# A change to a kernel

A Trainium2 kernel in raw Bass. Each change is traced through the code before it is run; then its result is given, and at the end why.

## The inputs

From the reference program:

~~~python
D_MODEL = 1024
BATCH = 1
SEQ = 256
DEPTH = 1
N_META = 16
NORM_EPS = 1e-6
HG_HEADS = 8
HG_DK = D_MODEL // HG_HEADS
HG_DV = D_MODEL // HG_HEADS
HG_WIDTH = HG_HEADS * HG_DK
HG_CHUNK = 16
MLA_HEADS = 8
QK_NOPE = 128
QK_ROPE = 64
V_HEAD = 128
Q_LORA = 256
KV_LORA = 256
ROPE_THETA = 10000.0
ATTN_BLOCK = 128
FFN_HIDDEN = ((8 * D_MODEL + 3 * 256 - 1) // (3 * 256)) * 256
IN_SIZES = (HG_WIDTH, HG_WIDTH, HG_WIDTH, HG_WIDTH,
            Q_LORA, KV_LORA, QK_ROPE,
            D_MODEL, D_MODEL)
IN_COLS = sum(IN_SIZES)
DEPTH_2 = 2
D_MIX = D_MODEL
D_CONV = D_MIX // 2
CONV_WIDTH = 31
N_HEADS = 8
HEAD_DIM = 64
D_ATTN = N_HEADS * HEAD_DIM
N_IDX_HEADS = 8
IDX_DIM = 64
TOPK_MAX = 256
Q_BLOCK = 64
POS_BLOCK = 128
LN_EPS = 1e-5
IDX_SCALE = IDX_DIM ** -0.5
IDX_W_SCALE = N_IDX_HEADS ** -0.5
DEEPNORM_ALPHA = (2.0 * DEPTH_2) ** 0.25
DEEPNORM_BETA = (8.0 * DEPTH_2) ** -0.25
D_IN = sum(IN_SIZES_2)
_drawn_inputs = setup_inputs
def setup_inputs(seed=0):
    out = dict(first_inputs(seed))
    for name, value in second_inputs(seed + 1).items():
        if name != "x":
            out[name + "_2"] = value
    return out
def setup_inputs(seed=0):
    import zlib
    import numpy as np
    out = dict(_drawn_inputs(seed))
    spreads = {}
    factors = {'b_gate': 6.228,
     'lb_logits': 2.87,
     'q_a_norm_g': 4.014,
     'kv_a_norm_g': 3.595,
     'ffn_post_g': 2.691,
     'conv_b_2': 8.0,
     'conv_ln_g_2': 8.0,
     'conv_ln_b_2': 8.0,
     'post_ln_g_2': 3.706,
     'post_ln_b_2': 4.009}
    for name, (base, spread) in spreads.items():
        noise = np.random.default_rng([zlib.crc32(name.encode()), seed]).standard_normal(out[name].shape)
        drawn = base * np.exp(spread * noise) if base else spread * noise
        out[name] = __import__('jax').numpy.asarray(drawn.astype(out[name].dtype))
    for name, factor in factors.items():
        out[name] = (out[name] * factor).astype(out[name].dtype)
    return out
~~~

## The kernel

This version passes the check below. Parts that the changes do not touch are left out, as marked.

~~~python
from contextlib import ExitStack
import numpy as np
import concourse.bass as bass
from concourse import mybir
F32 = mybir.dt.float32
F32R = mybir.dt.float32r
U32 = mybir.dt.uint32
ALU = mybir.AluOpType
ACT = mybir.ActivationFunctionType
P = 128
META = 16
SEQ = 256
L = META + SEQ
D = 1024
DC = D // P
HEADS = 8
EPS_RMS = 1e-6
EPS_LN = 1e-5
NEG = -3.0e38
BIG = 3.0e38
LORA = 256
NOPE, ROPE, VDIM = 128, 64, 128
MLA_SCALE = float(NOPE + ROPE) ** -0.5
FFN = 2816
FC = FFN // P
FFN_ITEMS = FFN // 256
LEVELS = 7
GATE_COL = 4 * D + 2 * LORA + ROPE
DEPTH2 = 2
CONV_C = 512
CC = CONV_C // P
TAPS = 31
HD = 64
TOPK = min(256, L // 4)
ROUNDS = -(-TOPK // 8)
IDX_SCALE = float(HD) ** -0.5
IDX_W_SCALE = float(HEADS) ** -0.5
ATT_SCALE = float(HD) ** -0.5
ALPHA = (2.0 * DEPTH2) ** 0.25
COL2 = dict(a=0, g=512, zc=1024, q=1536, k=2048, v=2560, za=3072, qi=3584, ki=4096)
KEY_CHUNKS = [(0, 128), (128, 128), (256, 16)]
CONST = {}
# ... lines 43 to 47 left out
N_CONST = _at
def shape_constants():
    c = np.zeros((P, N_CONST), np.float32)
    def put(name, a):
        at, n = CONST[name]
        c[:a.shape[0], at:at + n] = a
# ... lines 54 to 71 left out
    for name, first, rows in (("causal_m", 0, META), ("causal_0", META, P), ("causal_1", META + P, P)):
        n = CONST[name][1]
        mask = np.where(np.arange(n)[None, :] <= first + np.arange(rows)[:, None], 0.0, NEG).astype(np.float32)
        put(name, np.tile(mask, (P // rows, 1)))
    return c
VEC_LIST = [("mix_pre_g", 8), ("mix_post_g", 8), ("ffn_pre_g", 8), ("ffn_post_g", 8), ("b_gate", 16),
            ("lb_logits", 16), ("hg_norm_g", 1), ("q_a_norm_g", 2), ("kv_a_norm_g", 2),
            ("conv_b_2", 8), ("conv_ln_g_2", 8), ("conv_ln_b_2", 8), ("post_ln_g_2", 16), ("post_ln_b_2", 16)]
VEC = {}
# ... lines 81 to 84 left out
N_VEC = _at
TAP_COL = [N_VEC, N_VEC + TAPS * CC]
N_COLS = N_VEC + 2 * TAPS * CC
SLOTS = 3
ITEM_N = 2048
def items(name, n):
    return [(f"{name}{i}", 1) for i in range(n)]
STREAM = (items("c", 2) + [("kpe", 2)] + items("hg", 4) + items("wqb", 2) + items("wkvb", 2) + items("hg", 12)[4:]
# ... lines 93 to 100 left out
def pieces(item):
    if item.startswith("ffo"):
        return [(P, 0, 0, 6, P), (P, 6, 0, 5, P)]
    if item == "kpe":
        return [(2 * ROPE, 0, 0, DC, 2 * ROPE)]
    if item[2:] == "kw":
        return [(HD + HEADS, 0, 0, DC, HD + HEADS)]
    return [(2 * P, 0, 0, DC, P), (2 * P, 0, P, DC, P)]
PAIRS, PIECE_N = 4, DC * P
BY_DVE = 2
PIECES = [(n, m) for n, _ in STREAM if not n.startswith(("wqb", "wkvb")) for m in range(len(pieces(n)))]
SPLIT = {x: i for i, x in enumerate(PIECES)}
MLA_N = 2 * HEADS
DSA_TILES = 2 * HEADS
DSA_N = [DSA_TILES + 1, DSA_TILES]
DSA_LAG = 2
CLN_STEP = [10, 10]
FIRST_TREE = (15, 8, 4, 2, 1)
PLN_DVE = ["z0", "d0", "h1", "z1", "p1", "h2", "h3", "q1"]
# ... lines 120 to 122 left out
for _c in range(DC):
    PLN_DVE += [f"b{_c}"] + ([f"a{_c + 2}"] if _c + 2 < DC else [])
def pln(l, name):
    return l * len(PLN_DVE) + PLN_DVE.index(name) + 1
def part(name, c):
    return f"{name}{c // 2}", c % 2
def ffi_chunk(j, up):
    return f"ffi{j // 2 * 2 + up}", j % 2
Z_EARLY = 6
IDX_FIRST = [("q", 0), ("q", 1)]
IDX_FILL = [("q", 2), ("q", 3), ("k", 0), ("k", 1), ("k", 2), ("k", 3), ("v", 0), ("v", 1)]
ROPE_FILL = [("v", 2), ("v", 3), ("zc", 0), ("zc", 1), ("zc", 2), ("zc", 3), ("za", 0), ("za", 1)]
TAPS_AT_GATE = {1: 18, 2: 23}
TAPS_AT_ROPE = [36, 40, 44, 48, 52]
TAPS_AT_IDX = {s: 52 + 5 * (s // 2 + 1) for s in range(1, 16, 2)}
def z_chunks(l, s):
    n = DSA_N[l] + DSA_LAG + 1
    m = 8 - Z_EARLY
    return [("zc" if z < 4 else "za", z % 4) for z in range(Z_EARLY + s * m // n, Z_EARLY + (s + 1) * m // n)]
ORDER = [(n, i) for n, k in (("c0", 2), ("c1", 2), ("kpe", 1)) for i in range(k)]
# ... lines 143 to 147 left out
LEVEL_FILL = [part("gate", c) for c in range(4, 16)] + [part("hg", c) for c in range(24, 28)]
TURN_FILL = {2: (2,), 5: (3,)}
# ... lines 150 to 167 left out
CHUNK = {c: i for i, c in enumerate(ORDER)}
SLOT, USE, PREV = {}, {}, {}
# ... lines 170 to 177 left out
ENDS = {g: SPLIT[x] for x, g in CHUNK.items() if x in SPLIT}
BANK = [_g % 2 for _g in range(len(ORDER))]
# ... lines 180 to 182 left out
PS_AT = [0] * len(ORDER)
FFI_BANKS = (0, 1, 3, 4, 5, 6)
# ... lines 185 to 193 left out
BEFORE = [max([_p for _p in range(_g) if BANK[_p] == BANK[_g]], default=None) for _g in range(len(ORDER))]
OUT, _outs = [], dict(chunk_out=0, gated=0, h_mid=0, h_ready=0, state=0)
GATED = ["L0a0", "L0a1", "L1a0", "L1a1"] + [f"hgo{_j}" for _j in range(4)] + [f"ffi{2 * _j + 1}" for _j in range(FFN_ITEMS)]
# ... lines 197 to 204 left out
MLA_USED = dict(wqb0=("wqb", 9), wqb1=("wqb", 11), wkvb0=("wkvb", 12), wkvb1=("wkvb", 13))
def bass_blocks(nc, a, out):
    ctx = ExitStack()
    with ctx:
        def sb(name, shape, dt=F32):
            return ctx.enter_context(nc.sbuf_tensor(name, shape, dt))
        sems = {}
        def sem(name):
            if name not in sems:
                sems[name] = ctx.enter_context(nc.semaphore(name))
            return sems[name]
# ... lines 216 to 220 left out
        MEANS = (D, LORA, P, CONV_C)
        means = sb("means", [P, len(MEANS), P])
        meta_rows = sb("meta_rows", [P, P])
# ... lines 224 to 227 left out
        ZONE_A, ZONE_B = 10752, 13440
# ... lines 229 to 232 left out
        def in_zone(name, at, *shape):
            return nc.alloc_sbuf_tensor_at(name, [P, *shape], F32R, offset=zone_at + 4 * at)
        sq = sb("sq", [P, 2, L])
        nrm = sb("nrm", [P, 2, L])
        class Zone:
            def __init__(self, t, at=0):
                self.t, self.at = t, at
            def __call__(self, *shape):
                n = int(np.prod(shape))
                v = self.t[:, self.at:self.at + n]
                self.at += n
                if len(shape) == 2:
                    v = v.rearrange("p (a b) -> p a b", b=shape[1])
                if len(shape) == 3:
                    v = v.rearrange("p (a b c) -> p a b c", b=shape[1], c=shape[2])
                return v
        PS = ctx.enter_context(nc.psum_tensor("PS", [P, 8, 512], F32))
        def cst(name, rows=P):
            at, n = CONST[name]
            return const[0:rows, at:at + n]
        ident, rotm, cosT, sinT = cst("ident"), cst("rot"), cst("cos"), cst("sin")
        def vec(name, c):
            return cols[:, VEC[name] + c:VEC[name] + c + 1]
# ... lines 256 to 313 left out
        zT = ycat
        z_sq = Zone(zoneB, 4 * L + 3 * HEADS * HD)(DC, L)
        meta_taps = [u_t[:, :, :].rearrange("p a b -> p (a b)")[:, i * META * TAPS:(i + 1) * META * TAPS]
                     .rearrange("p (t j) -> p t j", j=TAPS) for i in range(2)]
        vT2 = keep[:, 0:4 * L].rearrange("p (c t) -> p c t", c=4)
        assert z.at <= 13440, z.at
        out_tok = zoneA[:, 0:2 * D].rearrange("p (t d) -> p t d", t=2)
        x_tok = zoneB[:, 8992:8992 + 2 * D].rearrange("p (t d) -> p t d", t=2)
        m_tok = zoneB[:, 8992 + 2 * D:8992 + 4 * D].rearrange("p (t d) -> p t d", t=2)
        x_nrm = zoneB[:, 4224:4224 + 3 * D].rearrange("p (t d) -> p t d", t=3)
        x_sums, x_rs = small[:, 48:51], small[:, 52:55]
        last_mean, last_sq, last_inv = small[:, 56:58], small[:, 58:60], small[:, 60:62]
        g_rows, b_rows = u_t[:, :, :].rearrange("p a b -> p (a b)")[:, 0:D], keep[:, 0:D]
        BLOCKS = [(t, half) for half in range(2) for t in range(2)]
        def block_at(t, half):
            return PS[:, 4 + 2 * t + half, :]
        def slot(name):
            return ring[:, SLOT[name], :]
        def w_ready(eng, name):
            eng.wait_ge(sem(f"slot{SLOT[name]}_full"), USE[name])
        def piece_views(i):
            name, m = PIECES[i]
            width, row, col, rows, n = pieces(name)[m]
            src = slot(name)[:, row * width:(row + rows) * width].rearrange("p (k n) -> p k n", n=width)[:, :, col:col + n]
            return (src,) + tuple(w[:, i % PAIRS, 0:n * rows].rearrange("p (k n) -> p k n", n=n) for w in (w_hi, w_lo))
        def out_of_psum(eng, name, m=0):
            by, count = OUT[CHUNK[name, m]]
            eng.wait_ge(sem(by), count)
        def tap_weight(l, j, c):
            return cols[:, TAP_COL[l] + CC * j + c:TAP_COL[l] + CC * j + c + 1]
        Q_TILES = [(META, P, META + P), (META + P, P, L)]
        MLA_STEPS = [(h, *t) for h in range(HEADS) for t in Q_TILES]
        TURN_BANKS = (6, 7, 2, 3)
        def dsa_step(i):
            t, h = divmod(i, HEADS)
            return t, h, (2 + t) * P, (META, META + P, 0)[t], (META + P, L, META)[t]
        CAUSAL = {0: "causal_m", META: "causal_0", META + P: "causal_1"}
        block = ctx.enter_context(nc.Block())
        @block.sync
        def _(sp):
            x2 = a["x"][0].rearrange("(t p) d -> p t d", p=P)
            sp.dma_start(x_tok[:, 0, :], x2[:, 0, :]).then_inc(sem("x0_in"), 16)
            sp.dma_start(const[:, 0:2 * P], a["constants"][:, 0:2 * P]).then_inc(sem("const_in"), 16)
            def free(name):
                before = PREV[name]
                if before in MLA_USED:
                    sp.wait_ge(sem("chunk_done"), CHUNK[MLA_USED[before]] + 1)
                elif before is not None:
                    sp.wait_ge(sem("w_lo"), SPLIT[before, len(pieces(before)) - 1] + 1)
            def full(name, ins):
                ins.then_inc(sem(f"slot{SLOT[name]}_full"), 16)
            def kview(w):
                return w.rearrange("(k p) n -> p k n", p=P)
            def load(name, w, n):
                k = w.shape[1]
                free(name)
                full(name, sp.dma_start(slot(name)[:, 0:k * n].rearrange("p (k n) -> p k n", k=k), w))
            w_in = kview(a["w_in"][0])
            def load_cols(name, w, count, c0=0, first=0):
                for i in range(first, count):
                    load(f"{name}{i}", w[:, :, c0 + i * 256:c0 + (i + 1) * 256], 256)
            load_cols("c", w_in, 2, 4 * D)
            sp.dma_start(m_tok[0:META, 1, :], a["meta_tokens_2"]).then_inc(sem("late_in"), 16)
            sp.dma_start(cols[:, N_VEC:N_COLS], a["columns"][:, N_VEC:N_COLS]).then_inc(sem("late_in"), 16)
            sp.dma_start(const[:, 2 * P:N_CONST], a["constants"][:, 2 * P:N_CONST]).then_inc(sem("late_in"), 16)
            def load_twice(name, w, n, cols_):
                free(name)
                dst = slot(name)[:, 0:DC * (n + 64)].rearrange("p (k n) -> p k n", k=DC)
                full(name, sp.dma_start(dst[:, :, 0:64], w[:, :, cols_:cols_ + 64]))
                full(name, sp.dma_start(dst[:, :, 64:64 + n], w[:, :, cols_:cols_ + n]))
# ... lines 384 to 401 left out
            for l in range(DEPTH2):
                w2 = kview(a["w_in_2"][l])
                for half in range(2):
                    for n in ("g", "a"):
                        load_cols(f"L{l}{n}", w2, half + 1, COL2[n], first=half)
                load(f"L{l}kw", w2[:, :, COL2["ki"]:COL2["ki"] + HD + HEADS], HD + HEADS)
                for n in ("qi", "q", "k", "v", "zc", "za"):
                    load_cols(f"L{l}{n}", w2, 2, COL2[n])
                load_cols(f"L{l}wo", kview(a["w_out_2"][l]), 4)
            sp.wait_ge(sem("first_taps"), CC)
            sp.wait_ge(sem("chunk_done"), CHUNK[f"L{DEPTH2 - 1}vt", 2] + 1)
            for dst, name in ((g_rows, "post_ln_g_2"), (b_rows, "post_ln_b_2")):
                row = a[name][DEPTH2 - 1]
                sp.dma_start(dst, bass.AP(tensor=row.tensor, offset=row.offset, ap=[[0, P], [1, D]]))\
                    .then_inc(sem("rows_in"), 16)
            for i, (t, half) in enumerate(BLOCKS):
                    sp.wait_ge(sem("out_ready"), i + 1)
                    cols_ = slice(half * 512, half * 512 + 512)
                    sp.dma_start(out[0, t * P:(t + 1) * P, cols_], out_tok[:, t, cols_]).then_inc(sem("stored"), 16)
            sp.wait_ge(sem("stored"), 4 * 16)
        @block.tensor
        def _(pe):
            mm = nc.tensor.matmul
            def bank_free(g):
                if BEFORE[g] is not None:
                    by, count = OUT[BEFORE[g]]
                    pe.wait_ge(sem(by), count)
            def done(ins):
                ins.then_inc(sem("chunk_done"), 1)
            def linear(g, lhs, rhs, n, k=DC, rows=P, ready=None):
                bank_free(g)
                for i in range(k):
                    if ready:
                        ready(i)
                    last = mm(PS[0:rows, BANK[g], 0:n], lhs(i), rhs(i), start=(i == 0), stop=(i == k - 1))
                done(last)
            def split_ready(i):
                pe.wait_ge(sem("w_lo"), i + 1)
            def three(out_, hi_w, lo_w, hi_x, lo_x, start, stop):
                mm(out_, hi_w, hi_x, start=start, stop=False)
                mm(out_, hi_w, lo_x, start=False, stop=False)
                return mm(out_, lo_w, hi_x, start=False, stop=stop)
            def chunk(name, m, x, t0=0, ready=None, free=None):
                g = CHUNK[name, m]
                split_ready(SPLIT[name, m])
                if free:
                    pe.wait_ge(*free)
                else:
                    bank_free(g)
                _, hi_w, lo_w = piece_views(SPLIT[name, m])
                hi_x, lo_x = x
                n = hi_x.shape[2] - t0
                rows = hi_w.shape[2]
                for i in range(DC):
                    if ready:
                        ready(i)
                    last = three(PS[0:rows, BANK[g], PS_AT[g]:PS_AT[g] + n], hi_w[:, i, :], lo_w[:, i, :],
                                 hi_x[:, i, t0:], lo_x[:, i, t0:], i == 0, i == DC - 1)
                done(last)
            def chunks_together(names, x, t0, ready, tail=2):
                hi_x, lo_x = x
                n = hi_x.shape[2] - t0
# ... lines 464 to 470 left out
                def step(side, i):
                    out_, hi_w, lo_w = side
                    return three(out_, hi_w[:, i, :], lo_w[:, i, :], hi_x[:, i, t0:], lo_x[:, i, t0:],
                                 i == 0, i == DC - 1)
# ... lines 475 to 483 left out
            def x_ready(tag):
                return lambda i: pe.wait_ge(sem(f"lo_{tag}"), i + 1)
            def mean_of(dim):
                return means[:, MEANS.index(dim), :]
            def norm_step(tag, c, count, bank, n, dim=D, first=0):
                pe.wait_ge(sem(f"sq_{tag}"), first + c + 1)
                mm(PS[:, bank, 0:n], mean_of(dim), sq[:, (first + c) % 2, 0:n], start=(c == 0),
                   stop=(c == count - 1)).then_inc(sem(f"sum_{tag}"), 1)
            def norm_sum(tag, count, bank, n, dim=D):
                for c in range(count):
                    norm_step(tag, c, count, bank, n, dim)
            def linear_norm(tag, chunks, n):
                for chunk in chunks:
                    chunk()
                pe.wait_ge(sem(f"sum_{tag}"), DC - 2)
                mm(PS[:, 2, 0:n], mean_of(D), nrm[:, 0, 0:n], start=True, stop=False)
                pe.wait_ge(sem(f"sq_{tag}"), DC)
                mm(PS[:, 2, 0:n], mean_of(D), sq[:, (DC - 1) % 2, 0:n], start=False, stop=True)\
                    .then_inc(sem(f"sum_{tag}"), 1)
            X = (x_hi, x_lo)
            pe.wait_ge(sem("const_in"), 16)
            for c in range(DC):
# ... lines 506 to 514 left out
                last.then_inc(sem("x_turned"), 1)
            pe.wait_ge(sem("means"), len(MEANS))
            for c in range(4):
                chunk(*part("c", c), X, ready=x_ready("pre") if c == 0 else None)
            chunk("kpe", 0, X)
            def turn_x(c):
                g = CHUNK["start", 1 + c]
                bank_free(g)
                b = PS[:, BANK[g], :]
                nc.tensor.transpose(b[:, 0:META], m_tok[0:META, 0, c * P:(c + 1) * P], ident[0:META, 0:META])
                for t in range(2):
                    last_ = nc.tensor.transpose(b[:, META + t * P:META + (t + 1) * P],
                                                x_tok[:, t, c * P:(c + 1) * P], ident)
                done(last_)
# ... lines 529 to 541 left out
            for h in range(HEADS):
                if h % 4 == 0:
                    w_ready(pe, f"wqb{h // 4}")
                linear(CHUNK["wqb", h], lambda i: wq[h // 4][:, i, h % 4, 0:NOPE], lambda i: c_nrm[:, i, META:L], SEQ,
                       k=2, ready=lambda i: pe.wait_ge(sem("c_nrm"), i + 1))
            for hp in range(HEADS // 2):
                g = CHUNK["wqb", HEADS + hp]
# ... lines 549 to 555 left out
            def rope(tag, i, src, bank):
                if i >= 2:
                    pe.wait_ge(sem(f"{tag}_roped"), i - 1)
                rows, n = src.shape
                mm(PS[0:rows, bank + i % 2, 0:n], rotm[0:rows, 0:rows], src, start=True, stop=True)\
                    .then_inc(sem(f"{tag}_rope"), 1)
            wkv = [slot(f"wkvb{i}").rearrange("p (k h c) -> p k h c", k=2, h=4) for i in range(2)]
            for h in range(HEADS):
                if h % 4 == 0:
                    w_ready(pe, f"wkvb{h // 4}")
                linear(CHUNK["wkvb", h], lambda i: wkv[h // 4][:, i, h % 4, 0:NOPE], lambda i: c_nrm[:, 2 + i, :], L,
                       k=2, ready=lambda i: pe.wait_ge(sem("c_nrm"), 2 + i + 1))
                if h >= 3:
                    out_of_psum(pe, "wqb", 11)
# ... lines 570 to 574 left out
            def attention_step(i, tag, steps, s_mm, o_mm, p_buf, pt_buf, probs, lag, o_banks):
# ... lines 576 to 591 left out
                if 0 <= j < n:
                    h, q0, nq, nk = steps[j]
                    pe.wait_ge(sem(f"{tag}_pt_out"), j + 1)
                    if j >= len(o_banks):
                        pe.wait_ge(sem(f"{tag}_o_out"), j + 1 - len(o_banks))
                    used = -(-nk // P)
                    for x in range(used):
# ... lines 599 to 601 left out
            def mla_scores(step, b):
                h, q0, nq, nk = step
                mm(b[:, 0:nk], qn[:, h, q0 - META:q0 - META + nq], kn[:, h, 0:nk], start=True, stop=False)
                return mm(b[:, 0:nk], qpe[:, h // 2, q0 - META:q0 - META + nq], kpr[:, h % 2, 0:nk], start=False, stop=True)
            def mla_out(h, x, nq, b, p_t, ends):
                return mm(b[:, 0:nq], vM[:, x, h * VDIM:(h + 1) * VDIM], p_t, **ends)
# ... lines 608 to 654 left out
            def head_sums(pair):
                pe.wait_ge(sem("sq_hg"), 2 * pair + 2)
                pe.wait_ge(sem("state"), HEADS)
                mm(PS[:, 2 + pair, :], mean_of(P), o_sq[:, 2 * pair:2 * pair + 2, :].rearrange("p a b -> p (a b)"),
                   start=True, stop=True).then_inc(sem("sum_hg"), 1)
            pe.wait_ge(sem("mla_o_out"), MLA_N)
            for h in range(HEADS):
# ... lines 662 to 688 left out
            pe.wait_ge(sem("sq_fpre"), DC)
            mm(PS[:, 2, 0:SEQ], mean_of(D), f_sq[:, DC - 1, :], start=False, stop=True).then_inc(sem("sum_fpre"), 1)
            for c in range(3, 4 * FFN_ITEMS):
                chunk(*part("ffi", c), X, META)
# ... lines 693 to 712 left out
            for l in range(DEPTH2):
                T = f"L{l}"
# ... lines 715 to 760 left out
                def dsa_attention(i):
                    A = f"{T}att"
# ... lines 763 to 833 left out
                chunks_together([part(f"{T}wo", c) for c in range(2)], X, q_from, x_ready(f"{T}y"))
                pe.wait_ge(sem("pln_z"), pln(l, "z0"))
                mm(PS[:, 2, 0:L - q_from], mean_of(P), zT[:, 0, q_from:L], start=True, stop=True).then_inc(sem("pln_sum"), 1)
                if l == DEPTH2 - 1:
                    break
# ... lines 839 to 841 left out
                for z, name, bank in ((nrm[:, 0, 0:n], "p6", 5), (nrm[:, 1, 0:n], "q6", 6)):
                    pe.wait_ge(sem("pln_z"), pln(l, name))
                    mm(PS[:, bank, 0:n], mean_of(D), z, start=True, stop=False)
                pe.wait_ge(sem("pln_z"), pln(l, "z7"))
                mm(PS[:, 5, 0:n], mean_of(D), zT[:, DC - 1, q_from:L], start=False, stop=True).then_inc(sem("pln_sum"), 1)
                pe.wait_ge(sem("pln_sq"), DC * l + DC)
                mm(PS[:, 6, 0:n], mean_of(D), z_sq[:, DC - 1, q_from:L], start=False, stop=True).then_inc(sem("pln_sum"), 1)
            def turn_out(c):
                pe.wait_ge(sem("z_gained"), c + 1)
                for t in range(2):
                    last_ = nc.tensor.transpose(block_at(t, c // 4)[:, c % 4 * P:c % 4 * P + P],
                                                hT[:, c, META + t * P:META + (t + 1) * P], ident)
                last_.then_inc(sem("out_turned"), 1)
            def column_sums(z, end):
                for t in range(2):
                    at = 2 * P + 2 * end + t
                    mm(PS[:, 3, at:at + 1], nrm[:, end, t * P:(t + 1) * P], mean_of(D)[:, 0:1], start=True, stop=False)
                    last_ = mm(PS[:, 3, at:at + 1], z[:, DC - 1, META + t * P:META + (t + 1) * P], mean_of(D)[:, 0:1],
                               start=False, stop=True)
                last_.then_inc(sem("column_sums"), 1)
            for c in range(2, DC):
                chunk(*part(f"{T}wo", c), X, META)
                turn_out(c - 2)
            turn_out(DC - 2)
            pe.wait_ge(sem("pln_z"), pln(DEPTH2 - 1, "z7"))
            column_sums(zT, 0)
            pe.wait_ge(sem("pln_sq"), DC * DEPTH2)
            column_sums(z_sq, 1)
            turn_out(DC - 1)
        @block.gpsimd
        def _(pool):
            sub = nc.gpsimd.tensor_tensor
            def lo_piece(i):
                src, hi_w, lo_w = piece_views(i)
                if i < BY_DVE:
                    pool.wait_ge(sem("first_w_hi"), i + 1)
                else:
                    pool.wait_ge(sem("w_hi"), i - BY_DVE + 1)
                sub(lo_w, src, hi_w, ALU.subtract).then_inc(sem("w_lo"), 1)
            def lo_items(first, last):
                for i in range(SPLIT[first, 0], SPLIT[last, len(pieces(last)) - 1] + 1):
                    lo_piece(i)
            def lo_x(tag, c, dst, src, hi_):
                pool.wait_ge(sem(f"hi_{tag}"), c + 1)
                sub(dst, src, hi_, ALU.subtract).then_inc(sem(f"lo_{tag}"), 1)
            def first_taps(l, c):
                u = upad[:, c, 0:META + TAPS - 1]
# ... lines 889 to 897 left out
                for i, half in enumerate(FIRST_TREE):
                    pool.wait_ge(sem("first_tap"), (len(FIRST_TREE) + 1) * c + i + 1)
                    sub(taps[:, :, 0:half], taps[:, :, 0:half], taps[:, :, n - half:n], ALU.add)\
                        .then_inc(sem("first_tap"), 1)
                    n -= half
                pool.wait_ge(sem("first_tap"), (len(FIRST_TREE) + 1) * (c + 1))
                bias = vec("conv_b_2", 4 * l + c).rearrange("p (t o) -> p t o", o=1).to_broadcast([P, META, 1])
                sub(acc[:, c, 0:META].rearrange("p (t o) -> p t o", o=1), taps[:, :, 0:1], bias, ALU.add)\
# ... lines 906 to 944 left out
            for l in range(DEPTH2):
                T = f"L{l}"
# ... lines 947 to 966 left out
        def _(act):
            af = nc.scalar.activation
            def take(name, m, dst, f=ACT.Copy, rows=P, c0=0, n=L, view=None, count=True, ahead=True, **kw):
                g = CHUNK[name, m]
                act.wait_ge(sem("chunk_done"), g + 1)
                src = PS[0:rows, BANK[g], PS_AT[g] + c0:PS_AT[g] + c0 + n]
                ins = af(dst, view(src) if view else src, f, **kw)
                if count:
                    ins.then_inc(sem("chunk_out"), 1)
                    if g in ENDS and ahead:
                        round_piece(ENDS[g] + PAIRS)
            def round_after(name, m):
                g = CHUNK[name, m]
                act.wait_ge(sem("chunk_done"), g + 1)
                round_piece(ENDS[g] + PAIRS)
            def round_piece(i):
                if i < len(PIECES):
                    src, hi_w, _ = piece_views(i)
                    w_ready(act, PIECES[i][0])
                    af(hi_w, src, ACT.Copy).then_inc(sem("w_hi"), 1)
            def warm(f):
                act.wait_ge(sem("small"), 1)
                af(small[:, 4:5], small[:, 0:1], f)
            def split(tag, c, dst, src, ready):
                act.wait_ge(*ready)
                af(dst, src, ACT.Copy).then_inc(sem(f"hi_{tag}"), 1)
            def squares(tag, c, src, wait, n, added=False):
                wait()
                if c >= 2:
                    act.wait_ge(sem(f"sum_{tag}"), max(c - 2, 1) if added else c - 1)
                af(sq[:, c % 2, 0:n], src, ACT.Square).then_inc(sem(f"sq_{tag}"), 1)
            def std(tag, sums, bank, eps, dst, guard=None):
                act.wait_ge(sem(f"sum_{tag}"), sums)
                act.wait_ge(sem("small"), 1)
                if guard:
                    act.wait_ge(*guard)
                af(dst, PS[:, bank, 0:dst.shape[1]], ACT.Sqrt, bias=eps).then_inc(sem(f"std_{tag}"), 1)
# ... lines 1004 to 1016 left out
            for half in range(2):
                cols_ = slice(512 * half, 512 * half + 512)
                af(x_nrm[:, 0, cols_], x_tok[:, 0, cols_], ACT.Copy, scale=x_rs[:, 0:1]).then_inc(sem(f"x_nrm{half}"), 1)
            act.wait_ge(sem("cols_in"), 16)
            for c in range(DC):
# ... lines 1022 to 1028 left out
            for tag, first in (("cq", 0), ("ckv", 2)):
                for c in range(2):
                    def ready():
                        out_of_psum(act, *part("c", first + c))
                        if tag == "ckv":
                            act.wait_ge(sem("sum_cq"), 2)
# ... lines 1035 to 1067 left out
                def exp():
                    h, q0, nq, nk = steps[i]
                    act.wait_ge(sem(f"{tag}_masked"), i + 1)
                    if i > lag:
                        act.wait_ge(sem(f"{tag}_pt"), i - lag)
                    af(p_buf[0:nq, i % (lag + 1), 0:nk], s_buf[0:nq, i % 2, 0:nk], ACT.Exp, scale=-1.0,
                       bias=r_buf[0:nq, i % 8, 0:1], accum_out=r_buf[0:nq, i % 8, 1:2])\
                        .then_inc(sem(f"{tag}_exp"), 1)
# ... lines 1076 to 1103 left out
            def take_gate(c):
                take(*part("gate", c), gates[:, c, :], ACT.Sigmoid, n=SEQ, bias=vec("b_gate", c))
# ... lines 1106 to 1125 left out
            def take_hg(c):
                take(*part("hg", 24 + c), hg[:, c, :], ACT.Silu, n=SEQ)
# ... lines 1128 to 1196 left out
            for l in range(DEPTH2):
                T = f"L{l}"
                q_from = 0 if l == 0 else META
                n_q = L - q_from
                def take_acc(pair):
                    act.wait_ge(sem(f"{T}tap"), 2 * TAPS * (pair + 1))
                    af(acc[:, 2 * pair:2 * pair + 2, META:L], PS[:, 6 + pair, :].rearrange("p (c t) -> p c t", c=2),
                       ACT.Copy).then_inc(sem("acc_out"), 1)
# ... lines 1205 to 1218 left out
                def take_proj(n, m):
                    dst = dict(q=q2[:, m, q_from:L], k=k2[:, m, :], v=vT2[:, m, :], zc=szc[:, m, q_from:L],
                               za=sza[:, m, q_from:L])[n]
                    take(*part(f"{T}{n}", m), dst, n=L if n in ("k", "v") else n_q)
# ... lines 1223 to 1246 left out
                def dsa_attention(i):
                    A = f"{T}att"
# ... lines 1249 to 1293 left out
                    act.wait_ge(sem("pln_z"), pln(l, f"z{c}" if c else "d0"))
# ... lines 1295 to 1301 left out
                    act.wait_ge(sem("last_var"), 1)
# ... lines 1303 to 1307 left out
                act.wait_ge(sem("pln_z"), pln(l, "var"))
                af(sq[:, 1, 0:n_q], sq[:, 1, 0:n_q], ACT.Sqrt, bias=eps_ln).then_inc(sem("std_pln"), 1)
                for c in range(DC):
                    act.wait_ge(sem("pln_z"), pln(l, f"b{c}"))
# ... lines 1312 to 1315 left out
        def _(dve):
            v = nc.vector
            order = [0]
            def link(ins):
                order[0] += 1
                ins.then_inc(sem("dve_order"), 1)
                dve.wait_ge(sem("dve_order"), order[0])
# ... lines 1323 to 1356 left out
            def rstd(tag, count, buf):
                dve.wait_ge(sem(f"std_{tag}"), count)
                link(v.reciprocal(buf, buf))
            def add_squares(tag, total=nrm[:, 0, 0:SEQ], square=lambda c: sq[:, c % 2, 0:SEQ]):
                for c in range(1, DC - 1):
                    dve.wait_ge(sem(f"sq_{tag}"), c + 1)
                    if c > 1:
                        dve.wait_ge(sem(f"sum_{tag}"), c - 1)
                    v.tensor_tensor(total, total if c > 1 else square(0), square(c), ALU.add).then_inc(sem(f"sum_{tag}"), 1)
            def split(tag, dst, src):
                v.tensor_copy(dst, src).then_inc(sem(f"hi_{tag}"), 1)
# ... lines 1368 to 1412 left out
            def forget(h):
                v.tensor_scalar(hf[:, h, :], hf[:, h, :], oml[:, h:h + 1], lb[:, h:h + 1], ALU.mult, ALU.add)\
                    .then_inc(sem("f_ready"), 1)
# ... lines 1416 to 1441 left out
            for lv in range(LEVELS + 1):
                for half in range(2):
# ... lines 1444 to 1460 left out
                    B = 1 << (lv - 1)
# ... lines 1462 to 1491 left out
            def gate_mla(c):
                out_of_psum(dve, *part("mlo", c))
                v.tensor_tensor(y_mla[:, c, :], y_mla[:, c, :], gates[:, DC + c, :], ALU.mult)\
                    .then_inc(sem("b_gated"), 1)
# ... lines 1496 to 1517 left out
            rstd("post", 1, nrm[:, 0, 0:SEQ])
            def add_normed(name, gain, by, then=None):
                for c in range(DC + 1):
                    if c < DC:
# ... lines 1522 to 1525 left out
                                               op0=ALU.mult, op1=ALU.mult).then_inc(sem("dve_order"), 1)
                    if c:
                        g = CHUNK[name(c - 1)]
                        y = PS[:, BANK[g], PS_AT[g]:PS_AT[g] + SEQ]
                        dve.wait_ge(sem("dve_order"), order[0] - (c < DC))
                        v.tensor_tensor(hT[:, c - 1, META:L], hT[:, c - 1, META:L], y, ALU.add).then_inc(sem(by), 1)
                    if c > 1 and then:
                        then(c - 2)
                if then:
                    then(DC - 1)
            def low(c):
                if c % 2 == 0:
                    dve.wait_ge(sem("hi_fpre"), c + 1)
                    v.scalar_tensor_tensor(out=x_lo[:, c, META:L], in0=hT[:, c, META:L], scalar=vec("ffn_pre_g", c),
                                           in1=x_hi[:, c, META:L], op0=ALU.mult, op1=ALU.subtract)\
                        .then_inc(sem("lo_fpre"), 1)
# ... lines 1542 to 1544 left out
            def scaled(j, up_):
                g = CHUNK[ffi_chunk(j, up_)]
                y = PS[:, BANK[g], 0:SEQ]
                dve.wait_ge(sem("chunk_done"), g + 1)
                return y, v.tensor_tensor(y, y, nrm[:, 1, 0:SEQ], ALU.mult)
# ... lines 1550 to 1565 left out
            for l in range(DEPTH2):
                T = f"L{l}"
                q_from = 0 if l == 0 else META
                n_all = L - q_from
                def taps(first, last):
                    for i in range(first, last):
                        pair, j, c = i // (2 * TAPS), i % (2 * TAPS) // 2, i // (2 * TAPS) * 2 + i % 2
                        w, total = tap_weight(l, j, c), PS[:, 6 + pair, i % 2 * SEQ:i % 2 * SEQ + SEQ]
                        if j == 0:
                            ins = v.tensor_scalar(total, upad[:, c, META:L], w, vec("conv_b_2", 4 * l + c), ALU.mult, ALU.add)
                        else:
                            dve.wait_ge(sem(f"{T}tap"), i - 1)
                            ins = v.scalar_tensor_tensor(out=total, in0=upad[:, c, META + j:j + L], scalar=w, in1=total,
                                                         op0=ALU.mult, op1=ALU.add)
                        ins.then_inc(sem(f"{T}tap"), 1)
                def gate_u(c):
                    out_of_psum(dve, *part(f"{T}g", c))
                    g = CHUNK[part(f"{T}a", c)]
                    dve.wait_ge(sem("chunk_done"), g + 1)
                    v.tensor_tensor(upad[:, c, TAPS - 1:TAPS - 1 + L], PS[:, BANK[g], 0:L], gsig[:, c, :], ALU.mult)\
                        .then_inc(sem("gated"), 1)
                    dve.wait_ge(sem("gated"), OUT[g][1])
# ... lines 1588 to 1603 left out
                for s in range(16):
# ... lines 1605 to 1610 left out
                    v.scalar_tensor_tensor(out=total if h < HEADS - 1 else score[:, t, 0:nk], in0=relu[:, s % 2, 0:nk],
                                           scalar=idx_w[:, t, h:h + 1], in1=cst(CAUSAL[q0]) if h == 0 else total,
                                           op0=ALU.mult, op1=ALU.add).then_inc(sem("score"), 1)
                    if s in TAPS_AT_IDX:
                        taps(at, TAPS_AT_IDX[s])
# ... lines 1616 to 1641 left out
                def centre(tag, count, src, bank_):
                    dve.wait_ge(sem(f"{tag}_mean"), 1)
                    for c in range(count):
                        v.tensor_tensor(src(c), src(c), PS[:, bank_, 0:n_all], ALU.subtract).then_inc(sem(f"{tag}_centred"), 1)
                def scale(tag, count, src):
                    rstd(tag, 1, nrm[:, 0, 0:n_all])
                    dve.wait_ge(sem(f"sq_{tag}"), count)
                    for c in range(count):
                        v.tensor_tensor(src(c), src(c), nrm[:, 0, 0:n_all], ALU.mult).then_inc(sem(f"{tag}_scaled"), 1)
                def normed(t):
                    link(v.reciprocal(at2_sum[:, HEADS * t:HEADS * t + HEADS], at2_sum[:, HEADS * t:HEADS * t + HEADS]))
                    dve.wait_ge(sem(f"{T}att_o"), HEADS * t + HEADS)
                    inv = at2_sum[:, HEADS * t:HEADS * t + HEADS].rearrange("p (h o) -> p h o", o=1)
                    v.tensor_tensor(o_tok[:, t, :].rearrange("p (h d) -> p h d", h=HEADS),
                                    PS[:, 6, :].rearrange("p (h d) -> p h d", h=HEADS),
                                    inv.to_broadcast([P, HEADS, HD]), ALU.mult).then_inc(sem("att_o_out"), 1)
                for s in range(DSA_N[l] + DSA_LAG + 1):
                    A = f"{T}att"
# ... lines 1660 to 1668 left out
                    if s == DSA_N[0]:
                        dve.wait_ge(sem(f"{A}_exp"), DSA_N[l])
                        if l == 0:
                            last = DSA_TILES
                            p = at2_p[:, last % (DSA_LAG + 1), 0:META]
                            link(v.reciprocal(at2_sum[:, last:last + 1], at2_sum[:, last:last + 1]))
                            v.tensor_scalar(p, p, at2_sum[:, last:last + 1], None, ALU.mult).then_inc(sem("meta_p"), 1)
                    if s in (HEADS + DSA_LAG, DSA_TILES + DSA_LAG):
                        dve.wait_ge(sem(f"{A}_exp"), s - DSA_LAG)
# ... lines 1678 to 1704 left out
                def after(name):
                    dve.wait_ge(sem("pln_z"), pln(l, name))
                def step(name, ins):
                    steps.append(name)
                    ins.then_inc(sem("pln_z"), 1)
                def residual(c):
                    step(f"h{c}", v.scalar_tensor_tensor(out=z[c], in0=h[c], scalar=ALPHA, in1=shift,
                                                         op0=ALU.mult, op1=ALU.subtract))
                def shifted(c):
                    dve.wait_ge(sem("chunk_done"), CHUNK[part(f"{T}wo", c)] + 1)
                    after(f"h{c}")
                    step(f"z{c}", v.tensor_tensor(z[c], z[c], y[c], ALU.add))
                steps = []
                dve.wait_ge(sem("chunk_done"), CHUNK[part(f"{T}wo", 0)] + 1)
                step("z0", v.scalar_tensor_tensor(out=z[0], in0=h[0], scalar=ALPHA, in1=y[0], op0=ALU.mult, op1=ALU.add))
                dve.wait_ge(sem("pln_sum"), 3 * l + 1)
# ... lines 1721 to 1727 left out
                dve.wait_ge(sem("pln_sq"), DC * l + 2)
                step("q1", v.tensor_tensor(q_sum, z_sq[:, 0, q_from:L], z_sq[:, 1, q_from:L], ALU.add))
                for c in range(2, DC - 1):
                    end = c == DC - 2
                    shifted(c)
                    after(f"z{c}")
                    step(f"p{c}", v.tensor_tensor(nrm[:, 0, 0:n] if end else z_sum, z_sum, z[c], ALU.add))
                    if c + 2 < DC:
                        residual(c + 2)
                    dve.wait_ge(sem("pln_sq"), DC * l + c + 1)
                    after(f"q{c - 1}")
                    step(f"q{c}", v.tensor_tensor(nrm[:, 1, 0:n] if end else q_sum, q_sum, z_sq[:, c, q_from:L], ALU.add))
                shifted(DC - 1)
                if l == DEPTH2 - 1:
                    assert steps == PLN_DVE[:len(steps)] and steps[-1] == "z7"
                    break
                def centred(c):
                    step(f"a{c}", v.tensor_tensor(z[c], z[c], mean, ALU.subtract))
                def normed_row(c):
                    after(f"a{c}")
                    step(f"b{c}", v.scalar_tensor_tensor(out=z[c], in0=z[c], scalar=vec("post_ln_g_2", 8 * l + c), in1=inv,
                                                         op0=ALU.mult, op1=ALU.mult))
                dve.wait_ge(sem("pln_m2"), l + 1)
                dve.wait_ge(sem("pln_sum"), 3 * l + 3)
                step("var", v.tensor_tensor(var, square, sq[:, 0, 0:n], ALU.subtract))
                centred(0)
                centred(1)
                dve.wait_ge(sem("std_pln"), l + 1)
                step("rec", v.reciprocal(inv, var))
                after("rec")
                for c in range(DC):
                    normed_row(c)
                    if c + 2 < DC:
                        centred(c + 2)
                assert steps == PLN_DVE
            sums = PS[:, 3, 2 * P:2 * P + 4]
            def gained(t, half):
                b = block_at(t, half)
                v.scalar_tensor_tensor(out=b, in0=g_rows[:, half * 512:half * 512 + 512], scalar=last_mean[:, t:t + 1], in1=b,
                                       op0=ALU.mult, op1=ALU.add).then_inc(sem("out_centred"), 1)
            dve.wait_ge(sem("column_sums"), 2)
            link(v.tensor_scalar(last_mean, sums[:, 0:2], -1.0, None, ALU.mult))
            link(v.tensor_tensor(last_inv, last_mean, last_mean, ALU.mult))
            v.tensor_tensor(last_sq, sums[:, 2:4], last_inv, ALU.subtract).then_inc(sem("last_var"), 1)
            dve.wait_ge(sem("rows_in"), 32)
            for half in range(2):
                dve.wait_ge(sem("out_turned"), 4 * half + 4)
                for t in range(2):
                    gained(t, half)
            dve.wait_ge(sem("last_std"), 1)
            link(v.reciprocal(last_inv, last_sq))
            for i, (t, half) in enumerate(BLOCKS):
                dve.wait_ge(sem("out_centred"), i + 1)
                cols_ = slice(half * 512, half * 512 + 512)
                v.scalar_tensor_tensor(out=out_tok[:, t, cols_], in0=block_at(t, half), scalar=last_inv[:, t:t + 1],
                                       in1=b_rows[:, cols_], op0=ALU.mult, op1=ALU.add).then_inc(sem("out_ready"), 1)
_INS = ["x", "meta_tokens", "w_in", "w_hg_o", "w_q_b", "w_kv_b", "w_mla_o", "w_out", "w_ffn_in", "w_ffn_out",
        "meta_tokens_2", "w_in_2", "w_out_2", "post_ln_g_2", "post_ln_b_2"]
def columns_of(inputs):
    rows = [np.asarray(inputs[name]).reshape(-1, P) for name, _ in VEC_LIST]
    return np.ascontiguousarray(np.concatenate(rows + [np.asarray(inputs["conv_w_2"]).reshape(-1, P)]).T)
def kernel(**inputs):
    import numpy as _np
    import concourse.bacc as _bacc
    from concourse import mybir as _mybir
    from concourse.bass_utils import run_bass_kernel_spmd as _run
    nc = _bacc.Bacc("TRN2", target_bir_lowering=False, num_devices=1)
    arrays, args = {}, {}
    for name in _INS + ["constants", "columns"]:
# ... lines 1797 to 1799 left out
        args[name] = nc.dram_tensor(f"in_{name}", arr.shape, _mybir.dt.from_np(arr.dtype), kind="ExternalInput").ap()
    out = nc.dram_tensor("out", (1, SEQ, D), F32, kind="ExternalOutput").ap()
# ... lines 1802 to 1805 left out
~~~

## The check

Each version is built for the chip and then run in the instruction-level simulator with its race detector on. The run must end, and the outputs must be finite and agree with the reference within bounds. A version can fail by a data race, a semaphore race, a deadlock, NaN or inf, wrong values, a read of memory that it has not written, or a refusal by the build. The simulator fills memory that was never written with NaN and refuses most reads of bytes that still belong to an earlier tile. The race detector takes semaphore waits and drains, with what follows from them, as order. Queue order serves between TensorE's matmuls and transposes, except in the row-tile case below; on another engine it does not order a compute instruction's write after an earlier compute instruction's read, whatever the distance. It also counts as data races, when nothing orders them, two engines on one PSUM bank and 32-partition quadrant, reads included; two matmuls from different row tiles of one tiling mode into one bank and quadrant; and two Pool instructions in which different Q7 cores both read or both write the same 16 partitions, the cores being counted from each operand's start partition. A wait on an engine's compute instruction covers its earlier compute instructions. Most reads of SBUF or PSUM bytes last written under another tensor's name are refused, padding included.

## Change 1, to the kernel above

~~~diff
--- before.py
+++ after.py
@@ -325,6 +325,9 @@
         last_mean, last_sq, last_inv = small[:, 56:58], small[:, 58:60], small[:, 60:62]
         g_rows, b_rows = u_t[:, :, :].rearrange("p a b -> p (a b)")[:, 0:D], keep[:, 0:D]
         BLOCKS = [(t, half) for half in range(2) for t in range(2)]
+        STORES = [(t, half, 0, 512) for t, half in BLOCKS[:3]] + [(*BLOCKS[3], c0, 256) for c0 in (0, 256)]
+        sums_7 = PS[:, BANK[CHUNK[part(f"L{DEPTH2 - 1}wo", DC - 2)]], SEQ:SEQ + 4]
+        sums_1, seven = PS[:, 3, 2 * P:2 * P + 4], meta_rows[:, 0:4]
         def block_at(t, half):
             return PS[:, 4 + 2 * t + half, :]
         def slot(name):
@@ -414,11 +417,11 @@
                 row = a[name][DEPTH2 - 1]
                 sp.dma_start(dst, bass.AP(tensor=row.tensor, offset=row.offset, ap=[[0, P], [1, D]]))\
                     .then_inc(sem("rows_in"), 16)
-            for i, (t, half) in enumerate(BLOCKS):
-                    sp.wait_ge(sem("out_ready"), i + 1)
-                    cols_ = slice(half * 512, half * 512 + 512)
-                    sp.dma_start(out[0, t * P:(t + 1) * P, cols_], out_tok[:, t, cols_]).then_inc(sem("stored"), 16)
-            sp.wait_ge(sem("stored"), 4 * 16)
+            for i, (t, half, c0, n) in enumerate(STORES):
+                sp.wait_ge(sem("out_ready"), i + 1)
+                cols_ = slice(half * 512 + c0, half * 512 + c0 + n)
+                sp.dma_start(out[0, t * P:(t + 1) * P, cols_], out_tok[:, t, cols_]).then_inc(sem("stored"), 16)
+            sp.wait_ge(sem("stored"), 16 * len(STORES))
         @block.tensor
         def _(pe):
             mm = nc.tensor.matmul
@@ -852,21 +855,33 @@
                     last_ = nc.tensor.transpose(block_at(t, c // 4)[:, c % 4 * P:c % 4 * P + P],
                                                 hT[:, c, META + t * P:META + (t + 1) * P], ident)
                 last_.then_inc(sem("out_turned"), 1)
-            def column_sums(z, end):
+            def sums_of_seven(end):
+                pe.wait_ge(sem("pln_z"), pln(DEPTH2 - 1, "pq"[end] + f"{DC - 2}"))
                 for t in range(2):
-                    at = 2 * P + 2 * end + t
-                    mm(PS[:, 3, at:at + 1], nrm[:, end, t * P:(t + 1) * P], mean_of(D)[:, 0:1], start=True, stop=False)
-                    last_ = mm(PS[:, 3, at:at + 1], z[:, DC - 1, META + t * P:META + (t + 1) * P], mean_of(D)[:, 0:1],
-                               start=False, stop=True)
+                    at = 2 * end + t
+                    last_ = mm(sums_7[:, at:at + 1], nrm[:, end, t * P:(t + 1) * P], mean_of(D)[:, 0:1], start=True, stop=True)
+                if end:
+                    last_.then_inc(sem("column_sums"), 1)
+            def sums_of_last(z, end):
+                for t in range(2):
+                    at = 2 * end + t
+                    last_ = mm(sums_1[:, at:at + 1], z[:, DC - 1, META + t * P:META + (t + 1) * P], mean_of(D)[:, 0:1],
+                               start=True, stop=True)
                 last_.then_inc(sem("column_sums"), 1)
-            for c in range(2, DC):
+            def beside_last(i):
+                if i in (5, 6):
+                    sums_of_seven(i - 5)
+                if i == 7:
+                    turn_out(DC - 2)
+            for c in range(2, DC - 1):
                 chunk(*part(f"{T}wo", c), X, META)
                 turn_out(c - 2)
-            turn_out(DC - 2)
+            turn_out(DC - 3)
+            chunk(*part(f"{T}wo", DC - 1), X, META, ready=beside_last)
             pe.wait_ge(sem("pln_z"), pln(DEPTH2 - 1, "z7"))
-            column_sums(zT, 0)
+            sums_of_last(zT, 0)
             pe.wait_ge(sem("pln_sq"), DC * DEPTH2)
-            column_sums(z_sq, 1)
+            sums_of_last(z_sq, 1)
             turn_out(DC - 1)
         @block.gpsimd
         def _(pool):
@@ -1737,6 +1752,9 @@
                     dve.wait_ge(sem("pln_sq"), DC * l + c + 1)
                     after(f"q{c - 1}")
                     step(f"q{c}", v.tensor_tensor(nrm[:, 1, 0:n] if end else q_sum, q_sum, z_sq[:, c, q_from:L], ALU.add))
+                if l == DEPTH2 - 1:
+                    dve.wait_ge(sem("column_sums"), 1)
+                    link(v.tensor_copy(seven, sums_7))
                 shifted(DC - 1)
                 if l == DEPTH2 - 1:
                     assert steps == PLN_DVE[:len(steps)] and steps[-1] == "z7"
@@ -1760,27 +1778,32 @@
                     if c + 2 < DC:
                         centred(c + 2)
                 assert steps == PLN_DVE
-            sums = PS[:, 3, 2 * P:2 * P + 4]
             def gained(t, half):
                 b = block_at(t, half)
                 v.scalar_tensor_tensor(out=b, in0=g_rows[:, half * 512:half * 512 + 512], scalar=last_mean[:, t:t + 1], in1=b,
                                        op0=ALU.mult, op1=ALU.add).then_inc(sem("out_centred"), 1)
             dve.wait_ge(sem("column_sums"), 2)
-            link(v.tensor_scalar(last_mean, sums[:, 0:2], -1.0, None, ALU.mult))
+            link(v.scalar_tensor_tensor(out=last_mean, in0=sums_1[:, 0:2], scalar=-1.0, in1=seven[:, 0:2],
+                                        op0=ALU.mult, op1=ALU.subtract))
+            dve.wait_ge(sem("rows_in"), 32)
+            dve.wait_ge(sem("out_turned"), 4)
+            for t in range(2):
+                gained(t, 0)
             link(v.tensor_tensor(last_inv, last_mean, last_mean, ALU.mult))
-            v.tensor_tensor(last_sq, sums[:, 2:4], last_inv, ALU.subtract).then_inc(sem("last_var"), 1)
-            dve.wait_ge(sem("rows_in"), 32)
-            for half in range(2):
-                dve.wait_ge(sem("out_turned"), 4 * half + 4)
-                for t in range(2):
-                    gained(t, half)
+            link(v.tensor_tensor(last_inv, last_inv, seven[:, 2:4], ALU.subtract))
+            dve.wait_ge(sem("column_sums"), 3)
+            v.tensor_tensor(last_sq, sums_1[:, 2:4], last_inv, ALU.subtract).then_inc(sem("last_var"), 1)
+            dve.wait_ge(sem("out_turned"), 8)
+            for t in range(2):
+                gained(t, 1)
             dve.wait_ge(sem("last_std"), 1)
             link(v.reciprocal(last_inv, last_sq))
-            for i, (t, half) in enumerate(BLOCKS):
-                dve.wait_ge(sem("out_centred"), i + 1)
-                cols_ = slice(half * 512, half * 512 + 512)
-                v.scalar_tensor_tensor(out=out_tok[:, t, cols_], in0=block_at(t, half), scalar=last_inv[:, t:t + 1],
-                                       in1=b_rows[:, cols_], op0=ALU.mult, op1=ALU.add).then_inc(sem("out_ready"), 1)
+            for t, half, c0, n in STORES:
+                dve.wait_ge(sem("out_centred"), BLOCKS.index((t, half)) + 1)
+                cols_ = slice(half * 512 + c0, half * 512 + c0 + n)
+                v.scalar_tensor_tensor(out=out_tok[:, t, cols_], in0=block_at(t, half)[:, c0:c0 + n],
+                                       scalar=last_inv[:, t:t + 1], in1=b_rows[:, cols_], op0=ALU.mult, op1=ALU.add)\
+                    .then_inc(sem("out_ready"), 1)
 _INS = ["x", "meta_tokens", "w_in", "w_hg_o", "w_q_b", "w_kv_b", "w_mla_o", "w_out", "w_ffn_in", "w_ffn_out",
         "meta_tokens_2", "w_in_2", "w_out_2", "post_ln_g_2", "post_ln_b_2"]
 def columns_of(inputs):
~~~

### Trace

1. The hunks in order, without judgement.
- Names: adds `STORES` (three 512-column stores and two of 256), `sums_7` (four columns at SEQ in the bank of wo chunk 6), `sums_1` (bank 3, columns 256 to 259), and `seven` (`meta_rows[:, 0:4]`).
- SP: output loop over `STORES`; touches `out_ready`, `stored`.
- PE: `column_sums` becomes `sums_of_seven` (bank of wo 6) and `sums_of_last` (bank 3). `beside_last` runs inside chunk 7. Semaphore `column_sums` now gets three increments.
- DVE, z loop: in the last layer waits for `column_sums` 1 and copies `sums_7` to `seven`.
- DVE, tail: mean from `sums_1` plus `seven`, `gained(t, 0)` moved ahead of the variance, a wait for `column_sums` 3, and output in five parts.

2. Do the stores match? `BLOCKS` is (0,0), (1,0), (0,1), (1,1). `STORES` gives (0,0,0,512), (1,0,0,512), (0,1,0,512), (1,1,0,256), (1,1,256,256). DVE increments `out_ready` five times in this order, and SP waits for 1 through 5. The last two slices are 512:768 and 768:1024 of `out_tok[:, 1]`. The final wait is 16 * 5 = 80, and five DMAs give 80. This closes by `sp.wait_ge(sem("stored"), 16 * len(STORES))`.

3. Is the arithmetic kept? Let m7 be the first two values of `seven` and m1 those of `sums_1`. The instruction gives -m1 - m7, the negated mean, as before. `last_inv` is mean squared, then mean squared minus q7. `last_sq` is q1 minus that, so q1 + q7 - mean squared. The signs close. Each `link` waits for its own instruction before the next one uses the result. The variance operand and the mean operands take only one tensor from PSUM, since `seven` is in SBUF.

4. Can `sums_of_seven(0)` meet DVE on wo 6's bank? On PE at i = 5 the wait is `pln(1, "p6")`. DVE's `shifted(6)` reads y[6] for z6, then `after("z6")` precedes p6, so that PSUM read has finished. Between p6 and the copy, DVE runs q6 on `q_sum`, `nrm` and `z_sq`, none of them in wo 6's bank. At i = 6 PE waits for q6 and writes columns 2 and 3, and the second matmul increments `column_sums` to 1. DVE waits for 1 before `v.tensor_copy(seven, sums_7)`. PE prints no later write to this bank if chunk 7 is elsewhere. The order on this bank is closed by the waits on p6, q6 and `column_sums` 1.

5. Does the `start=True` inside chunk 7 clear chunk 7's accumulation? `BANK` starts as `_g % 2`, so neighbours differ; some adjustments of it are left out. With neighbours in different banks, the clearing covers only wo 6's bank, whose group was finished. The Trainium skill's page PSUM — Partial Sum Buffer says that a first matmul clears written-bits over its own bank and quadrants, not data, so four one-column single-matmul groups in a row also keep their values.

6. Can chunk 7 wait for itself? At i = 5, p6 needs z6, which needs `chunk_done` for wo 6, given before chunk 7. At i = 6, q6 needs the square of z6. At i = 7, `turn_out(6)` needs `z_gained` 7. ACT waits for `z{c}` in its loop, and the gain itself is in left-out lines; the printed wait for c = 6 is on z6, not on z7. DVE's new wait for `column_sums` 1 needs q6, which DVE issued before it. No printed cycle.

7. Transposes: `range(2, 7)` gives `turn_out` 0 to 4, then 5, 6 and 7, eight increments in order. `gained(t, 0)` uses banks 4 and 6 after `out_turned` 4. Later transposes, c = 4 to 7, use banks 5 and 7. `gained(t, 1)` waits for 8. Disjoint banks close the overlap in the first half.

8. Bank 3: who orders PE and DVE there? PE issues:
- wait for z7, `sums_of_last(zT, 0)` into columns 256 and 257, `column_sums` becomes 2;
- `pe.wait_ge(sem("pln_sq"), DC * DEPTH2)`, which is 16;
- `sums_of_last(z_sq, 1)` into columns 258 and 259, `column_sums` becomes 3.

DVE waits for `column_sums` 2 and then runs the mean instruction with `in0=sums_1[:, 0:2]`, a read of bank 3 over all 128 partitions. The question is whether this read is ordered with the second pair of matmuls, which write bank 3 over the same partitions.

9. The old code raised `column_sums` once per call, so its value 2 meant that both calls had finished, and no PE write to bank 3 was left when DVE read. In the new code the first increment belongs to `sums_of_seven(1)`, so value 2 covers only `sums_of_last(zT, 0)`. The write to columns 258 and 259 is covered by 3, which DVE waits for only later, ahead of `last_sq`.

10. Does `pln_sq` 16 close it from the other side? It is raised by ACT's square of z7, whose printed wait is `pln_z` at z7. DVE raises z7 in `shifted(DC - 1)`, before the mean instruction. The mean instruction increments only `dve_order`, and no printed PE or ACT wait before the second matmuls names that semaphore. So PE may write columns 258 and 259 before, during or after DVE's read of columns 256 and 257.

11. Do separate columns help? The same PSUM page says that a TensorE write and a VectorE read in one bank and quadrant collide even at disjoint columns. The check counts two engines on one bank and quadrant likewise. Both accesses cover all four quadrants of bank 3. The suspicion of step 8 stands.

12. Remaining places. `meta_rows[:, 0:4]` is written by the linked copy before its reads; its earlier readers lie in left-out lines. The output reads of `block_at(t, half)` follow the matching `out_centred`. `last_std` still follows `last_var`, so `last_inv` is free when the reciprocal writes it. None changes step 11.

13. Weighing: the values, counts and stores agree, and no printed deadlock appears. The fault that remains is the unordered pair on bank 3: DVE's mean read after `column_sums` 2 against PE's squared sums after `pln_sq` 16. It needs no rare schedule, since no semaphore path joins them either way. The forecast is a data race on a PSUM bank.

Verdict before the run: it fails with a data race (chance of passing: 6 in 100).

### Result

The version failed with a data race.

~~~text
PsumBankConflict: PSUM bank conflict (core 0): DVE READ(PS) and the earlier PE WRITE(PS) both use PSUM bank 3, partitions 0-31, and nothing orders them: the earlier instruction is PE instruction #6218 and engine DVE is only synchronized with PE instructions through #6216.
Prior Instruction I-7631 :  PE Matmult out=[dt.float32@PS_set+1795:[[4096, 128], [1, 1]]] in=[dt.float32@means_set:[[512, 128], [1, 1]], dt.float32@zoneB_set+4672:[[13440, 128], [1, 128]]] start_tensor_calc=True stop_tensor_calc=True tile_size=(128, 128) tile_position=(0, 0)  update:S[column_sums]++1
Current Instruction I-12258 : DVE TensorScalarPtr wait:S[column_sums]>=2 out=[dt.float32@small_set+56:[[64, 128], [1, 2]]] in=[dt.float32@PS_set+1792:[[4096, 128], [1, 2]], -1, dt.float32@meta_rows_set:[[128, 128], [1, 2]]] op0=AluOpType.mult reverse0=False op1=AluOpType.subtract reverse1=False apply_transpose=False is_tensor_scalar_addr=False is_scalar_tensor_tensor=True is_tensor_tensor_scan=False negate_second_output=False  update:S[dve_order]++1
~~~

## Trying a fix

Steps 8 to 11 found it: DVE #I-12258 reads `sums_1[:, 0:2]` (PS+1792) after `column_sums` 2, and PE matmult I-7631 (#6218) writes PS+1795, the last squared sum; DVE is synchronized only through #6216. A repair must separate the banks. Delaying the mean until 3 would also order them, but gives up the early start.

~~~diff
--- before.py
+++ after.py
@@ -328,5 +328,6 @@
         STORES = [(t, half, 0, 512) for t, half in BLOCKS[:3]] + [(*BLOCKS[3], c0, 256) for c0 in (0, 256)]
         sums_7 = PS[:, BANK[CHUNK[part(f"L{DEPTH2 - 1}wo", DC - 2)]], SEQ:SEQ + 4]
-        sums_1, seven = PS[:, 3, 2 * P:2 * P + 4], meta_rows[:, 0:4]
+        sums_1 = [PS[:, bank, 2 * P:2 * P + 2] for bank in (3, 2)]
+        seven = meta_rows[:, 0:4]
         def block_at(t, half):
             return PS[:, 4 + 2 * t + half, :]
@@ -865,6 +866,5 @@
             def sums_of_last(z, end):
                 for t in range(2):
-                    at = 2 * end + t
-                    last_ = mm(sums_1[:, at:at + 1], z[:, DC - 1, META + t * P:META + (t + 1) * P], mean_of(D)[:, 0:1],
+                    last_ = mm(sums_1[end][:, t:t + 1], z[:, DC - 1, META + t * P:META + (t + 1) * P], mean_of(D)[:, 0:1],
                                start=True, stop=True)
                 last_.then_inc(sem("column_sums"), 1)
@@ -1784,5 +1784,5 @@
                                        op0=ALU.mult, op1=ALU.add).then_inc(sem("out_centred"), 1)
             dve.wait_ge(sem("column_sums"), 2)
-            link(v.scalar_tensor_tensor(out=last_mean, in0=sums_1[:, 0:2], scalar=-1.0, in1=seven[:, 0:2],
+            link(v.scalar_tensor_tensor(out=last_mean, in0=sums_1[0], scalar=-1.0, in1=seven[:, 0:2],
                                         op0=ALU.mult, op1=ALU.subtract))
             dve.wait_ge(sem("rows_in"), 32)
@@ -1793,5 +1793,5 @@
             link(v.tensor_tensor(last_inv, last_inv, seven[:, 2:4], ALU.subtract))
             dve.wait_ge(sem("column_sums"), 3)
-            v.tensor_tensor(last_sq, sums_1[:, 2:4], last_inv, ALU.subtract).then_inc(sem("last_var"), 1)
+            v.tensor_tensor(last_sq, sums_1[1], last_inv, ALU.subtract).then_inc(sem("last_var"), 1)
             dve.wait_ge(sem("out_turned"), 8)
             for t in range(2):
~~~

The mean read keeps bank 3, while the squared sums go to bank 2 and are read after `column_sums` 3. PE writes them only after z7, which follows the last `residual` and the copy of `sums_7`, so DVE's earlier bank uses are behind it. Counts and values stay. The risks are an omitted later reader of bank 2 and a hidden fault in the reordered tail, such as an omitted reader of `meta_rows`; both look small. Chance of passing: 88 in 100.

The patched version passed the check.

The patched version passed, so the simulator finds bank 3 ordered and the values right; it was not run on a chip. The patch cures the fault, adds no wait and gives up no part of the change. "A repair must separate the banks" is too strong: a wait for `column_sums` 3 before the mean would order the pair too. That bank 2 has no late reader rested partly on left-out lines; the printed code shows no other place to mend.

## Why change 1 failed

The deciding rule is the one for PSUM banks, from the check and the Trainium skill's PSUM page: a TensorE write and a VectorE read in one bank and quadrant need an order, disjoint columns included. Before the change, `column_sums` 2 gave it, as both calls had then finished.

A chip is exposed too: by that page such an overlap raises `PSUM_COLLISION`, and such reads mostly return wrong data. Whether they overlap in time was not run.

The trace in hindsight. The forecast was right, and steps 8 to 11 decided it; they hold. The patched version keeps the stores, the signs and the work inside chunk 7, which supports steps 2 to 7. Step 5 rested on left-out adjustments of `BANK`, step 6 on the unprinted gain, and step 12 on the unprinted readers of `meta_rows`; the pass supports all three in the simulator.

To carry over. When a change adds an increment ahead of existing ones, recount which instructions each unchanged wait value still covers, and check for an access by another engine, read or write, that the value no longer covers and that falls in a PSUM bank and quadrant the waiting engine uses, disjoint columns included.
